# A change to a kernel

A Trainium2 kernel in raw Bass. Each change is traced through the code before it is run; then its result is given, and at the end why.

## The inputs

From the reference program:

~~~python
D_MODEL = 1024
BATCH = 1
SEQ = 128
DEPTH = 2
DEC_BATCH = 1
DEC_SEQ = 512
PAST_LEN = 128
GRID_W = 64
EPS = 1e-6
ML_HEADS = 4
ML_DIM = 64
ML_WIDTH = ML_HEADS * ML_DIM
ML_CHUNK = 128
CM_GROUPS = 4
CM_DIM = 64
CM_WIDTH = CM_GROUPS * CM_DIM
CM_CHUNK = 128
MLA_HEADS = 8
MLA_NOPE = 64
MLA_ROPE = 32
MLA_V = 64
MLA_Q_RANK = 256
MLA_KV_RANK = 256
MLA_WIDTH = MLA_HEADS * MLA_V
MLA_QBLOCK = 128
ROPE_AXIS = MLA_ROPE // 2
ROPE_THETA = 10000.0
MIX_WIDTH = ML_WIDTH + CM_WIDTH + MLA_WIDTH
IN_SPLITS = (ML_WIDTH, ML_WIDTH, ML_WIDTH, ML_WIDTH, ML_HEADS, ML_HEADS, ML_HEADS, ML_HEADS, CM_WIDTH, CM_WIDTH, MLA_Q_RANK, MLA_KV_RANK, MLA_ROPE)
IN_COLS = 4 * ML_WIDTH + 4 * ML_HEADS + 2 * CM_WIDTH + MLA_Q_RANK + MLA_KV_RANK + MLA_ROPE
PEER_HEADS = 8
PEER_NKEYS = 128
PEER_EXPERTS = PEER_NKEYS * PEER_NKEYS
PEER_DKEY = 256
PEER_TOPK = 16
PEER_TOKBLOCK = 128
kernel_name = 'hybrid_mlstm_sgu_mla_peer_diffusion_step'
~~~

The reference program's inputs, by name, type and shape:

~~~text
x_prompt: float32 [1, 128, 1024]
x_sample: float32 [1, 512, 1024]
c: float32 [1, 1024]
cache_mla_ckv: float32 [1, 2, 128, 256]
cache_mla_krope: float32 [1, 2, 128, 32]
state_mlstm_C: float32 [1, 2, 2, 4, 64, 64]
state_mlstm_n: float32 [1, 2, 2, 4, 64]
state_mlstm_m: float32 [1, 2, 2, 4]
c_ctx: float32 [1024]
norm1_g: float32 [2, 1024]
ada_w: float32 [2, 1024, 6144]
ada_b: float32 [2, 6144]
w_in: float32 [2, 1024, 2096]
mlstm_gate_b: float32 [2, 16]
cm_norm_g: float32 [2, 256]
cm_ws: float32 [2, 4, 128, 128]
cm_b: float32 [2, 4, 128]
mla_q_norm_g: float32 [2, 256]
mla_w_uq: float32 [2, 256, 768]
mla_kv_norm_g: float32 [2, 256]
mla_w_ukv: float32 [2, 256, 1024]
w_out: float32 [2, 1024, 1024]
norm2_g: float32 [2, 1024]
peer_w_q: float32 [2, 1024, 2048]
peer_subkeys: float32 [2, 2, 128, 128]
peer_u: float32 [2, 16384, 1024]
peer_v: float32 [2, 16384, 1024]
final_g: float32 [1024]
~~~

## The kernel

This version passes the check below. Parts that the changes do not touch are left out, as marked.

~~~python
import math
from contextlib import ExitStack
import numpy as np
import concourse.bass as bass
from concourse import mybir
F32 = mybir.dt.float32
F32R = mybir.dt.float32r
BF16 = mybir.dt.bfloat16
U32 = mybir.dt.uint32
ALU = mybir.AluOpType
ACT = mybir.ActivationFunctionType
AX = mybir.AxisListType
P = 128
# ... lines 14 to 16 left out
NT = 5
T = NT * P
NS = 4
EPS = 1e-6
H = 4
HD = 64
AH = 8
ROPE = 32
# ... lines 25 to 27 left out
RH = 8
TOP = 16
SLOTS = RH * TOP
NKEYS = 128
STAIRS = ((0, 1, 16, 0), (1, 3, 8, 16), (4, 4, 4, 40), (8, 8, 1, 56))
NCAND = 64
MASKED = -1e30
ROWS = 36
GB = 64
HOTS = 4
HALF = T // 2
GT = 2
TG = GT * P
TD = T - TG
# ... lines 42 to 48 left out
MK, MV, MO, CU, CV, CQ, CKV = range(7)
CMQ, CSMALL = 7, 8
R_A, R_WK, R_WIN, R_EM = range(4)
def col(ap, n):
    return ap.unsqueeze(len(ap.shape)).to_broadcast(list(ap.shape) + [n])
# ... lines 54 to 58 left out
    def sem(self, name):
        if self.cleared:
            return self.cleared.pop()
        s = self.nc.alloc_semaphore(name)
        self.sems.append(s)
        return s
def chain_of(eng, sem):
    count = [0]
    def link(ins):
        count[0] += 1
        ins.then_inc(sem, 1)
        eng.wait_ge(sem, count[0])
    return link
def build_program(nc, a, o):
    K = Counts(nc)
    ctx = ExitStack()
    def sb(name, shape, dt=F32, stack=ctx):
        return stack.enter_context(nc.sbuf_tensor(name, shape, dt))
# ... lines 77 to 79 left out
    ident = sb("ident", [P, P])
# ... lines 81 to 86 left out
    ps = ctx.enter_context(nc.psum_tensor("ps", [P, 8, 512], F32))
# ... lines 88 to 90 left out
    def normalise(act, dve, pe, which, n, first=lambda: None, between=lambda t: None):
        sh, sc = 2 * which, 2 * which + 1
        xn, places = n["x_n"], n["places"]
        if act is not None:
            def high(t):
                act.wait_ge(n["ta"], t + 1)
                act.wait_ge(n["td"], t + 1)
                act.activation(n["hi"](t), n["whole"](t), ACT.Copy).then_inc(n["hs"], 1)
            act.activation(rstd[:, 0:NT], ss[:, 0:NT], ACT.Sqrt, bias=eps_col[:, 0:1], scale=1.0 / D).then_inc(n["rt"], 1)
            first()
            for t in range(NT):
                c = 0 if t == 0 else 1
                act.wait_ge(n["tp"], t + 1)
# ... lines 104 to 113 left out
        if dve is not None:
# ... lines 115 to 117 left out
            def scaled(t):
                if t >= 2:
                    dve.wait_ge(n["tp"], t - 1)
                dve.tensor_scalar(xn[:, t % 2, :], x[:, t, :], rstd[:, t:t + 1], None,
                                  ALU.mult).then_inc(n["xn"], 1)
            def low(t):
                dve.wait_ge(n["hs"], t + 1)
                dve.tensor_tensor(n["lo"](t), n["whole"](t), n["hi"](t), ALU.subtract).then_inc(n["ls"], 1)
            scaled(0)
            for t in range(NT):
# ... lines 128 to 130 left out
                dve.wait_ge(n["tp"], t + 1)
# ... lines 132 to 141 left out
        if pe is not None:
            for t in range(NT):
# ... lines 144 to 150 left out
                ins.then_inc(n["tp"], 1)
# ... lines 152 to 162 left out
    def modulate(dve, m, rows, ring, junk, j, first=0):
        n = 2 * (j - first)
        for v in range(2):
            if n + v >= len(junk):
                dve.wait_ge(m["used"], n + v - len(junk) + 1)
            dve.tensor_tensor_reduce(junk[(n + v) % len(junk)], ring[(j - first) % len(ring)], rows[:, v, :], 1.0, 0.0,
                                     ALU.mult, ALU.add, column(j, v)).then_inc(m["used"], 1)
    def finish_modulation(dve, link, which, norm):
        shift, scale = modT[:, 2 * which, :, :], modT[:, 2 * which + 1, :, :]
        at = 4 if which == 0 else 2
# ... lines 173 to 175 left out
    def clear_counts(sems, gathered=()):
        for s in gathered:
            nc.gpsimd.wait_ge(s, 16 * (2 * GT * SLOTS // RING))
# ... lines 179 to 188 left out
    def place(at, *tensors):
        with ExitStack() as stack:
            if at:
                sb(f"below_{tensors[0][0]}", [P, at // 4], stack=stack)
            placed = [sb(name, shape, dt, stack) for name, shape, dt in tensors]
        return placed
    n1_hi, n1_lo = place(0, ("n1_hi", [P, KD, T], F32R), ("n1_lo", [P, KD, T], F32R))
    wuq, wuk, wuv, cos_sin, mixed, xn = place(
# ... lines 197 to 209 left out
    w_hi, w_lo, normT, mod_ring = place(
        117760, ("w_hi", [P, 2, KD, 256], F32R), ("w_lo", [P, 2, KD, 256], F32R),
        ("normT", [P, 2, KD], F32), ("mod_ring", [P, MOD_SLOTS, D], F32))
    w_odd, w_even = place(163520, ("w_odd", [P, KD, 256], F32), ("w_even", [P, KD, 256], F32))
    w_raw = [w_even[:, :, :], w_odd[:, :, :]]
    rowq, r_b, wsT, normg = place(117760, ("rowq", [ROWS, 4, T], F32), ("r_b", [ROWS, T], F32), ("wsT", [P, H, P], F32),
                                  ("normg", [P, 3, 256], F32))
    kT, val, wT, swT, kw, nd, dd = place(
        87040, ("kT", [QK, AH, KT * P], F32), ("val", [P, KT, 512], F32), ("wT", [P, 2, 512], F32), ("swT", [P, 2, 512], F32),
        ("kw", [P, 2, 256], F32), ("nd", [P, H, HD + 1], F32), ("dd", [P, 2, H], F32))
    (r_u, v1, sel8, maskb, ident_b, cn, dec, r_prev, r_end, r_dec, r_m, gate_b, m0, cmb, amax, qT, rot) = place(
        136000, ("r_u", [ROWS, T], F32), ("v1", [P, NT, H, HD + 1], F32), ("sel8", [ROWS, 8, P], F32), ("maskb", [P, 2, 512], BF16),
        ("ident_b", [P, P], BF16), ("cn", [P, 2, 6, 2, HD + 1], F32), ("dec", [P, 8, NT], F32), ("r_prev", [ROWS, NT], F32),
        ("r_end", [ROWS, NT], F32), ("r_dec", [ROWS, NT], F32), ("r_m", [ROWS, 1], F32), ("gate_b", [ROWS, 2], F32),
        ("m0", [ROWS, 1], F32), ("cmb", [P, H], F32), ("amax", [P, 4, 4], F32), ("qT", [P, AH, T], F32), ("rot", [P, 2, 512], F32))
    hd_hi, hd_lo, slots, h2rows, chosen, gates, base = place(
# ... lines 226 to 231 stand in the diff
        72224, ("gate1", [P, 2, D], F32), ("mix_hi", [P, KD, T], F32R), ("mix_lo", [P, KD, T], F32R),
        ("wout_hi", [P, 2, KD, 256], F32R), ("wout_lo", [P, 2, KD, 256], F32R))
    wq_hi, wq_lo, wq = place(154144, ("wq_hi", [P, 2, KD, P], F32R), ("wq_lo", [P, 2, KD, P], F32R), ("wq", [P, 3, KD, P], F32))
    hot, = place(55840, ("hot", [P, TOP, 2 * NT, SLOTS], BF16))
    pqT, topv, topf, best, pos, gsum = place(
        96800, ("pqT", [P, 2, T], F32), ("topv", [P, NT, RH, 2, TOP], F32), ("topf", [P, 2, NT, TOP, RH], BF16),
        ("best", [P, NT, RH, TOP], F32), ("pos", [P, NT, SLOTS], U32), ("gsum", [P, 2, NT, RH], F32))
# ... lines 239 to 246 stand in the diff
        ("hot1", [P, HOTS, 4, NKEYS], F32), ("hot2", [P, HOTS, 4, NKEYS], F32))
    gt, dots, dots_now, v_hi, v_lo, a_hi, a_lo, y, u_hi, u_lo, v_raw = place(
        88608, ("gt", [P, 2, NB, 4, GB], F32), ("dots", [P, GT, SLOTS], F32), ("dots_now", [P, GT, BODY * PER // GT], F32),
        ("v_hi", [P, 2, D], F32R), ("v_lo", [P, 2, D], F32R), ("a_hi", [P, 4, TD], F32R), ("a_lo", [P, 4, TD], F32R),
        ("y", [P, GT, D], F32), ("u_hi", [P, 2, KD, P], F32R), ("u_lo", [P, 2, KD, P], F32R), ("v_raw", [P, 4, D], F32))
    bwd = xn[:, :, :].rearrange("p a b -> p (a b)")[:, 0:NT * 256].rearrange("p (t e) -> p t e", t=NT)
    r_i, r_e, r_f = rowq[:, R_A, :], rowq[:, R_WK, :], rowq[:, R_WIN, :]
    def pj(t, c):
        if c in (MK, MO):
            return proj_a[:, t, (MK, MO).index(c), :]
        return proj_b[:, t, (MV, CU, CV, CQ, CKV).index(c), :]
# ... lines 258 to 267 left out
    with nc.Block() as block:
        @block.sync
        def _(sp):
            sp.dma_start(c_rows[:, :, :], a["c"].partition_broadcast(P)).then_inc(c_load0, 16)
            for i in range(len(FIRST) - 1):
# ... lines 273 to 275 left out
                if i == 2:
                    sp.dma_start(mod_bias[:, :, :], a["ada_bT"][DEPTH - 1]).then_inc(load, 16)
                    sp.dma_start(normT[:, :, :], a["normT"][DEPTH - 1]).then_inc(load, 16)
                    sp.dma_start(ident[:, :], a["ident"]).then_inc(load, 16)
# ... lines 280 to 287 left out
        def _(dve):
# ... lines 289 to 293 left out
            for j in range(2 * KD):
                if j in FIRST:
                    dve.wait_ge(first_mod["slot"][FIRST.index(j)], 16)
# ... lines 297 to 309 left out
    K.cleared = list(K.sems)
# ... lines 311 to 324 left out
    n1 = dict(tp=K.sem("n1_psum"), ta=K.sem("n1_act"), td=K.sem("n1_dve"), rt=K.sem("n1_root"),
# ... lines 326 to 330 left out
    def project(l):
        def done(c):
            return NT * (c + 1) if c < CMQ else NT * CMQ + 4 * (c - CMQ + 1)
        with nc.Block() as block:
# ... lines 335 to 360 left out
            def _(pe):
# ... lines 362 to 373 left out
                for c in range(9):
                    if c == 5:
                        pe.wait_ge(g_ready, 1)
                        pe.wait_ge(n1["ta"], NT)
                        pe.transpose(ps[0:4 * KD, 4, 0:P], gate_cols[:, :, :, :].rearrange("p a v k -> p (a v k)"), ident[:, :]).then_inc(g_psum, 1)
# ... lines 379 to 393 left out
            def _(act):
                def high_w(c):
# ... lines 396 to 400 left out
                    act.activation(w_hi[:, c % 2, :, :], w_raw[c % 2], ACT.Copy).then_inc(w_high, 1)
# ... lines 402 to 405 left out
                act.wait_ge(n1["tp"], NT)
                act.wait_ge(n1["xn"], NT)
                n = squared = 0
                for c in range(9):
                    if c == 5:
                        act.wait_ge(g_psum, 1)
                        act.activation(mod_turned[:, :], ps[0:4 * KD, 4, 0:P], ACT.Copy).then_inc(g_taken, 1)
                    for i in range(NT if c < CMQ else 4):
                        act.wait_ge(proj_psum, n + 1)
                        if c < CMQ:
                            act.activation(pj(i, c), ps[:, n % 4, 0:256], ACT.Copy).then_inc(proj_taken, 1)
                        else:
                            b, half = i // 2, i % 2
                            to, rows = (mqT, P) if c == CMQ else (smallT, QK)
                            act.activation(to[0:rows, b, half * HALF:(half + 1) * HALF], ps[0:rows, n % 4, 0:HALF],
                                           ACT.Copy).then_inc(proj_taken, 1)
                        n += 1
                        if c in (CV, CQ, CKV):
                            act.wait_ge(proj_taken, n)
                            at = 3 * i + (CV, CQ, CKV).index(c)
                            act.activation(square_junk[:, :], pj(i, c), ACT.Square, accum_out=ss[:, at:at + 1]).then_inc(sq15, 1)
# ... lines 427 to 434 left out
            def _(pool):
                for c in range(2):
                    pool.wait_ge(w_high, c + 1)
                    pool.tensor_tensor(w_lo[:, c % 2, :, :], w_raw[c % 2], w_hi[:, c % 2, :, :],
                                       ALU.subtract).then_inc(w_split, 1)
            @block.vector
            def _(dve):
# ... lines 442 to 445 left out
                def part(j):
                    dve.wait_ge(mod["slot"][j % MOD_SLOTS], 16 * (j // MOD_SLOTS + 1))
                    modulate(dve, mod, c_rows, ring, junk, j)
                    if j in LOW_W:
# ... lines 450 to 452 left out
                        dve.tensor_tensor(w_lo[:, c % 2, :, :], w_raw[c % 2], w_hi[:, c % 2, :, :],
                                          ALU.subtract).then_inc(w_split, 1)
                dve.wait_ge(c_in, 16)
                dve.wait_ge(n1["tp"], NT)
# ... lines 457 to 463 left out
                dve.sem_inc(g_ready, 1)
# ... lines 465 to 536 left out
    def mix_and_retrieve(l):
# ... lines 538 to 553 left out
        with nc.Block() as block:
            @block.sync
            def _(sp):
                sp.dma_start(cos_sin[HD:QK, :, :], a["cos_sin"]).then_inc(rows_load, 16)
                sp.dma_start(cos_sin[QK:P, 1, :], a["cos_sin"][:, 1, :]).then_inc(rows_load, 16)
# ... lines 559 to 584 left out
                    if j >= 3:
                        sp.wait_ge(wq_split, j - 2)
                    sp.dma_start(wq[:, j % 3, :, :], a["wq"][l, j]).then_inc(wq_slot[j % 3], 16)
                for j in range(3):
                    load_wq(j)
# ... lines 590 to 595 stand in the diff
                for j in range(3, 2 * RH):
                    load_wq(j)
            @block.tensor
            def _(pe):
                for t in range(NT):
# ... lines 601 to 603 left out
                    pe.transpose(ps[:, b, 0:P], pj(t, MK)[:, 0:P], ident[:, :])
                    pe.transpose(ps[:, b, P:2 * P], pj(t, MK)[:, P:2 * P], ident[:, :]).then_inc(kq_psum, 1)
# ... lines 606 to 633 left out
                for q in range(4):
                    for t in range(NT):
                        at = ((q % 2) * NT + t) * ROWS
# ... lines 637 to 665 left out
                def back(n):
# ... lines 667 to 679 left out
                    if s < NT - 1:
                        for m in range(H):
                            hp, hh = m // 2, m % 2
                            h = hh * 2 + hp
                            at = (H + hh) * (HD + 1)
# ... lines 685 to 812 left out
                def normed_turn(t):
                    b = 2 * (t % 2)
                    pe.wait_ge(n2_xn, t + 1)
                    if t >= GT:
                        pe.wait_ge(rows_back, min(t - GT + 1, GT))
# ... lines 818 to 823 left out
                def turn_back(t):
# ... lines 825 to 827 left out
                    for k in range(KD):
                        ins = pe.transpose(ps[:, b + k // 4, (k % 4) * P:(k % 4 + 1) * P], whole2(t)[:, k, :], ident[:, :])
                    ins.then_inc(rows_psum, 1)
                def query(j, half):
                    b = 4 + 2 * (j % 2) + half
                    pe.wait_ge(wq_split, j + 1)
                    if j < 2:
                        pe.wait_ge(hi_ready, (GT, NT)[half])
                        pe.wait_ge(lo_ready, (GT, NT)[half])
                        pe.wait_ge(y_taken, 4 * NT - 3 + (b - 4))
                    else:
                        pe.wait_ge(pq_taken, query_at(j - 2, half) + 1)
                    for k in range(KD):
                        for m, (wl, hl) in enumerate(PASSES):
                            ins = pe.matmul(ps[:, b, 0:(TG, TD)[half]], (wq_hi, wq_lo)[wl][:, j % 2, k, :], h_part(hl, half)[:, k, :],
# ... lines 843 to 849 stand in the diff
                    for t in range(NT):
                        b = 2 * (j % 2) + t // 4
                        ins = pe.matmul(ps[:, b, (t % 4) * P:(t % 4 + 1) * P], pqT[:, j % 2, t * P:(t + 1) * P],
                                        skT[:, j % 2, :], start=True, stop=True)
                    ins.then_inc(sc_psum, 1)
# ... lines 855 to 869 left out
                query(0, 1)
                key_scores(0)
                query(1, 1)
                for j in range(1, 2 * RH):
                    if j + 1 < 2 * RH:
# ... lines 875 to 889 stand in the diff
                    ins = act.activation(v1[:, t, :, 0:HD], pj(t, MV).rearrange("p (h e) -> p h e", h=H), ACT.Copy)
                ins.then_inc(v1_ready, 1)
                for t in range(NT):
                    act.wait_ge(kq_psum, t + 1)
                    act.activation(mkT[:, :, t * P:(t + 1) * P], ps[:, 6 + t % 2, 0:2 * P].rearrange("p (a b) -> p a b", a=2),
                                   ACT.Copy).then_inc(kq_taken, 1)
                act.wait_ge(nf_ready, 1)
                act.activation(r_e[:, :], r_e[:, :], ACT.Exp).then_inc(log_ready, 1)
# ... lines 898 to 900 left out
                for t in range(NT):
# ... lines 902 to 904 left out
                    act.activation(ckvT[:, :, kt * P:(kt + 1) * P],
                                   ps[:, 4 + t % 2, 2 * P:4 * P].rearrange("p (a b) -> p a b", a=2),
                                   ACT.Copy).then_inc(lat_taken, 1)
                for h in range(AH):
# ... lines 909 to 911 left out
                    act.activation(qT[0:QK, h, 0:P], ps[0:QK, b + 1, 0:P], ACT.Copy).then_inc(q_act, 1)
                act.wait_ge(rows_in, 1)
                act.activation(rowq[:, 1:4, :], rowq[:, 1:4, :], ACT.Exp).then_inc(rows_exp, 1)
                act.activation(r_dec[:, :], r_dec[:, :], ACT.Exp).then_inc(rows_exp, 1)
# ... lines 916 to 960 left out
                def high_wout(c):
# ... lines 962 to 964 left out
                    act.activation(wout_hi[:, c % 2, :, :], wout[c % 2], ACT.Copy).then_inc(wout_high, 1)
                def high_wq(j):
# ... lines 967 to 970 left out
                    act.activation(wq_hi[:, j % 2, :, :], wq[:, j % 3, :, :], ACT.Copy).then_inc(wq_high, 1)
# ... lines 972 to 978 left out
                def modulated(t):
                    c = 0 if t == 0 else 1
                    act.wait_ge(n2_psum, t + 1)
                    if t >= 2:
                        act.wait_ge(lo_ready, t - 1)
                        act.wait_ge(rows_psum, min(t - 1, GT))
# ... lines 985 to 988 left out
                def high(t):
                    act.wait_ge(n2_act, t + 1)
                    act.wait_ge(n2_dve, t + 1)
                    act.activation(h_tile(0, t), whole2(t), ACT.Copy).then_inc(hi_ready, 1)
# ... lines 993 to 995 left out
                for t in range(NT):
                    act.wait_ge(mt_psum, t + 1)
                    act.activation(mix_hi[:, :, t * P:(t + 1) * P], turned_mix(t), ACT.Copy).then_inc(mt_high, 1)
# ... lines 999 to 1011 left out
                act.activation(h2rows[:, 0, :], ps[:, 0:2, :].rearrange("p a b -> p (a b)"), ACT.Copy).then_inc(rows_back, 1)
                root(3)
                modulated(2)
                high(2)
                root(4)
                modulated(3)
# ... lines 1018 to 1023 stand in the diff
                    if half == 0 and 2 <= j < 2 * RH - 1:
                        high_wq(j + 1)
                    act.wait_ge(pq_psum, n + 1)
                    if j >= 2:
# ... lines 1028 to 1039 stand in the diff
                    pool.wait_ge(wout_high, c + 1)
                    pool.tensor_tensor(wout_lo[:, c % 2, :, :], wout[c % 2], wout_hi[:, c % 2, :, :],
                                       ALU.subtract).then_inc(wout_split, 1)
                def low_wq(j):
                    pool.wait_ge(wq_high, j + 1)
                    pool.tensor_tensor(wq_lo[:, j % 2, :, :], wq[:, j % 3, :, :], wq_hi[:, j % 2, :, :],
                                       ALU.subtract).then_inc(wq_split, 1)
                low_wout(0)
                low_wout(1)
                low_wq(0)
                low_wq(1)
# ... lines 1051 to 1067 stand in the diff
                dve.memset(v1[:, :, :, HD:HD + 1], 1.0).then_inc(v1_ready, 1)
                dve.memset(cn[:, :, 0, :, :], 0.0)
                dve.memset(r_b[:, :], 0.0)
                dve.memset(r_u[:, :], 0.0)
                dve.memset(r_prev[:, :], 0.0)
# ... lines 1073 to 1075 left out
                dve.tensor_scalar(r_i[:, :], smallT[0:ROWS, 0, :], gate_b[:, 0:1], None, ALU.add)
                link(dve.tensor_scalar(r_f[:, :], smallT[0:ROWS, 1, :], gate_b[:, 1:2], None, ALU.add))
# ... lines 1078 to 1080 left out
                dve.tensor_tensor(krT[HD:QK, 2 * P:], smallT[HD:QK, 0, P:], cos_sin[HD:QK, 0, :], ALU.mult)
# ... lines 1082 to 1121 left out
                dve.sem_inc(rows_in, 1)
# ... lines 1123 to 1129 left out
                for h in range(0, AH, 2):
# ... lines 1131 to 1136 left out
                    dve.sem_inc(q_turned, 1)
# ... lines 1138 to 1141 left out
                dve.sem_inc(cols_taken, 1)
# ... lines 1143 to 1156 left out
                def taken(n):
# ... lines 1158 to 1162 left out
                    dve.sem_inc(nd_taken, 1)
                    if s < NT - 1:
                        to = 5 if s == 0 else s + 1
                        for m in range(H):
# ... lines 1167 to 1169 left out
                            at = (H + hh) * (HD + 1)
# ... lines 1171 to 1184 left out
                dve.tensor_copy(kT[HD:QK, :, :], krT[HD:QK, :].unsqueeze(1).to_broadcast([ROPE, AH, KT * P])).then_inc(kr_ready, 1)
# ... lines 1186 to 1235 left out
                for n in range(SHARED, UNITS):
# ... lines 1237 to 1242 left out
                    if 0 <= t < NT and n % 2 == 1:
                        link(dve.tensor_tensor(mixed[:, t, 0:256], mixed[:, t, 0:256], bwd[:, t, :], ALU.add))
                        link(dve.tensor_tensor(mixed[:, t, 0:256], mixed[:, t, 0:256], proj_a[:, t, 1, :], ALU.mult))
                        dve.sem_inc(ml_done, 1)
                finish(UNITS - 1)
                for t in range(NT):
                    dve.wait_ge(mt_high, t + 1)
                    dve.tensor_tensor(mix_lo[:, :, t * P:(t + 1) * P], turned_mix(t), mix_hi[:, :, t * P:(t + 1) * P],
                                      ALU.subtract).then_inc(mt_low, 1)
                dve.wait_ge(g1_load, 16)
                def mixed_in(n):
# ... lines 1254 to 1257 left out
                    dve.sem_inc(y_taken, 1)
                    dve.tensor_tensor(x[:, t, span], x[:, t, span], y_gated[:, n % 2, :], ALU.add).then_inc(x_mixed[c], 1)
# ... lines 1260 to 1263 left out
                def modulated(t):
                    c = 0 if t == 0 else 1
                    dve.wait_ge(n2_psum, t + 1)
                    if t >= 2:
                        dve.wait_ge(lo_ready, t - 1)
                        dve.wait_ge(rows_psum, min(t - 1, GT))
# ... lines 1270 to 1273 left out
                def low(t):
                    dve.wait_ge(hi_ready, t + 1)
                    dve.tensor_tensor(h_tile(1, t), whole2(t), h_tile(0, t), ALU.subtract).then_inc(lo_ready, 1)
# ... lines 1277 to 1317 left out
                    for t in range(NT):
                        dve.wait_ge(top_step, second[t])
                        left_read[name, t] = counted(dve.max_index(i(t)[:, 8:16], v(t)[:, 8:16], left(t)))
                def pairs(h):
                    dve.wait_ge(cand_ready, h + 1)
# ... lines 1323 to 1329 stand in the diff
                    dve.wait_ge(sc_psum, j + 1)
                    top16(lambda t: ps[:, b + t // 4, (t % 4) * P:(t % 4 + 1) * P], lambda t: topv[:, t, h, half, :],
                          lambda t: topi[:, t, h, half, :], lambda t: rest1[:, t, :], "rest1")
                    dve.wait_ge(top_step, step[0])
# ... lines 1334 to 1349 stand in the diff
                link(dve.tensor_copy(posw[:, 2, :, :].rearrange("p t (s h) -> p t s h", **by_rank),
                                     pos[:, :, :].rearrange("p t (h s) -> p t s h", **by_rank)))
                link(dve.tensor_copy(posw[:, 0:2, :, :].rearrange("p n t (s h) -> p (n t) s h", **by_rank),
                                     pos12[:, :, :, :].rearrange("p n t (h s) -> p (n t) s h", **by_rank)))
                eighth, fourth, whole, start = (posw[:, n, :, :] for n in range(4))
                i_at, j_at = posf[:, 0, :, :], posf[:, 1, :, :]
                link(dve.tensor_scalar(eighth, eighth, -1.0, 0.0, ALU.add, ALU.max))
                link(dve.scalar_tensor_tensor(fourth, fourth, -6.0, eighth, ALU.add, ALU.max))
                link(dve.scalar_tensor_tensor(i_at, whole, -48.0, fourth, ALU.add, ALU.max))
                dve.tensor_scalar(eighth, i_at, 8.0, 8.0, ALU.mult, ALU.add)
                link(dve.tensor_scalar(fourth, i_at, 4.0, 24.0, ALU.mult, ALU.add))
                link(dve.scalar_tensor_tensor(eighth, i_at, 16.0, eighth, ALU.mult, ALU.min))
# ... lines 1362 to 1395 stand in the diff
        if t < GT:
            return h_part(hl, 0)[:, :, t * P:(t + 1) * P]
        return h_part(hl, 1)[:, :, (t - GT) * P:(t - GT + 1) * P]
    def whole2(t):
        return norm2[:, t % 2, :].rearrange("p (k s) -> p k s", k=KD)
    out_order = [(c, t) for c in range(2) for t in range(NT)] + [
        (2, 0), (2, 1), (2, 2), (3, 0), (3, 1), (2, 3), (3, 2), (2, 4), (3, 3), (3, 4)]
    queries = [(0, 0), (1, 0), (0, 1), (1, 1)] + [(j, half) for j in range(2, 2 * RH) for half in range(2)]
    def query_at(j, half):
        return queries.index((j, half))
    d_load = K.sem("d_load")
# ... lines 1407 to 1417 left out
    sc_psum = K.sem("sc_psum")
    sc_taken = K.sem("sc_taken")
    d_chain = K.sem("d_chain")
    gate_in = K.sem("gate_in")
    gate_exp = K.sem("gate_exp")
# ... lines 1423 to 1434 stand in the diff
    u_in = [K.sem(f"u_in{i}") for i in range(4)]
    row_in = [K.sem(f"row_in{i}") for i in range(RING)]
    staged = K.sem("staged")
    hots_ready = K.sem("hots_ready")
# ... lines 1439 to 1445 left out
    def gather(pool, n):
        table, m = ("u_rows", n) if n < GT * SLOTS else ("v_rows", n - GT * SLOTS)
# ... lines 1448 to 1450 left out
    def gate_matrices(l):
        quads = GB // 4
        turns = NB // 2
        with nc.Block() as block:
# ... lines 1455 to 1465 left out
            def _(dve):
                dve.wait_ge(e_load, 16)
                dve.sem_inc(staged, 1)
                with dve.Fori(0, turns) as i:
                    dve.tensor_copy(stage[:, :, :], slots[:, :, bass.ds(i * (2 * GB), 2 * GB)]).then_inc(staged, 1)
# ... lines 1471 to 1485 left out
            def _(pool):
# ... lines 1487 to 1491 left out
                with pool.Fori(0, turns) as i:
                    pool.wait_ge(staged, i + 2)
                    for q in range(2 * quads):
                        pool.wait_ge(hots_used, i * (2 * quads) + q + 1)
                        pool.sem_inc(pool_quads, 1)
# ... lines 1497 to 1501 left out
            def _(pe):
                pe.sem_inc(hots_used, HOTS)
# ... lines 1504 to 1514 left out
            def _(act):
                act.sem_inc(gm_taken, 8)
                act.sem_inc(gm_stored[0], 16)
                act.sem_inc(gm_stored[1], 16)
                act.wait_ge(e_load, 16)
                with act.Fori(0, turns) as i:
                    def gather(n):
# ... lines 1522 to 1525 left out
                        act.activation(gmat[:, 1 - b, :, q * 4:(q + 1) * 4], ps[:, n % 8, :].rearrange("p (t k) -> p k t", t=4),
                                       ACT.Copy).then_inc(gm_taken, 1)
# ... lines 1528 to 1538 left out
    K.cleared = list(mixer_sems)
# ... lines 1540 to 1560 left out
    late_sems = u_in + row_in + gm_stored + [g_load] + [
        s for s in mixer_sems if s not in K.cleared] + K.sems[K.sems.index(gm_stored[1]) + 1:]
# ... lines 1563 to 1565 left out
    def experts(l):
        with nc.Block() as block:
# ... lines 1568 to 1600 left out
            def _(pe):
                pe.sem_inc(hid_psum, 2)
                pe.sem_inc(out_psum, 4)
# ... lines 1604 to 1637 left out
            def _(act):
                def high_u(g, b):
                    act.wait_ge(u_in[b % 4], g * 32 + b // 4 * 16 + 16)
                    act.wait_ge(hid_psum, g * BODY + b + 1)
                    act.activation(u_hi[:, b % 2, :, :], u_raw[:, b % 4, :, :], ACT.Copy).then_inc(u_high, 1)
                def high_v(g, b):
                    act.wait_ge(v_in[b % 4], g * 32 + b // 4 * 16 + 16)
                    act.wait_ge(out_psum, g * BODY + b + 3)
                    act.activation(v_hi[:, b % 2, :], v_raw[:, b % 4, :], ACT.Copy).then_inc(v_high, 1)
                def body(g, last=False):
                    for b in range(BODY):
                        act.wait_ge(hid_psum, g * BODY + b + 3)
                        act.activation(ps[:, b % 2, 0:TD], ps[:, b % 2, 0:TD], ACT.Gelu_apprx_tanh).then_inc(hid_act, 1)
# ... lines 1651 to 1654 left out
                        act.activation(a_hi[:, b % 4, :], ps[:, b % 2, 0:TD], ACT.Copy).then_inc(a_high, 1)
# ... lines 1656 to 1677 left out
            def _(dve):
                link = chain_of(dve, f_chain)
                def low_u(g, b):
                    dve.wait_ge(u_high, g * BODY + b + 1)
                    dve.tensor_tensor(u_lo[:, b % 2, :, :], u_raw[:, b % 4, :, :], u_hi[:, b % 2, :, :],
                                      ALU.subtract).then_inc(u_split, 1)
# ... lines 1684 to 1686 left out
                def gate(g, b):
                    dve.wait_ge(g_in[b // 4], g * 16 + 16)
                    dve.wait_ge(hid_act, g * BODY + b + 1)
                    at = ps[:, b % 2, 0:TD].rearrange("p (b t) -> p b t", t=GB)
                    dve.tensor_tensor(at, at, gt[:, b // 4, :, b % 4, :], ALU.mult).then_inc(gated, 1)
                def low_a(g, b):
                    dve.wait_ge(a_high, g * BODY + b + 1)
                    dve.tensor_tensor(a_lo[:, b % 4, :], ps[:, b % 2, 0:TD], a_hi[:, b % 4, :], ALU.subtract).then_inc(a_ready, 1)
                def low_v(g, b):
                    dve.wait_ge(v_high, g * BODY + b + 1)
                    dve.tensor_tensor(v_lo[:, b % 2, :], v_raw[:, b % 4, :], v_hi[:, b % 2, :], ALU.subtract).then_inc(v_split, 1)
                def dot(g, m):
                    row = picked_rows[:, m % RING, :]
                    dve.wait_ge(row_in[m % RING], g * (16 * BODY * PER // RING) + m // RING * 16 + 16)
                    dve.tensor_tensor_reduce(row, row, h2rows[:, m % GT, :], 1.0, 0.0, ALU.mult, ALU.add,
                                             dots_now[:, m % GT, m // GT:m // GT + 1]).then_inc(row_used, 1)
                def weigh(g, m):
                    row, to = picked_rows[:, m % RING, :], y[:, m % GT, :]
                    dve.wait_ge(row_in[m % RING], g * (16 * BODY * PER // RING) + m // RING * 16 + 16)
                    dve.wait_ge(row_used, g * (BODY * PER) + m - GT + 1)
                    dve.scalar_tensor_tensor(to, row, dots_now[:, m % GT, m // GT:m // GT + 1], to, ALU.mult, ALU.add).then_inc(row_used, 1)
# ... lines 1708 to 1737 left out
                for t in range(NT):
                    which = gate2[:, (0 if t == 0 else 1), :]
                    if t < GT:
                        add = y[:, t, :]
                        link(dve.tensor_tensor(add, add, which, ALU.mult))
                    else:
                        add = picked_rows[:, t % 2, :]
                        dve.wait_ge(out_tile, t - GT + 1)
                        at = 2 + 2 * (t - GT)
                        link(dve.tensor_tensor(add, ps[:, at:at + 2, :].rearrange("p a b -> p (a b)"), which, ALU.mult))
                    dve.tensor_tensor(x[:, t, :], x[:, t, :], add, ALU.add).then_inc(x_done, 1)
# ... lines 1749 to 1756 left out
    with nc.Block() as block:
# ... lines 1758 to 1768 left out
        def _(dve):
            dve.wait_ge(f_sq, 1)
            dve.wait_ge(f_load, 16)
            dve.reciprocal(rstd[:, 0:NT], rstd[:, 0:NT]).then_inc(f_norm, 1)
# ... lines 1773 to 1777 left out
def constants():
    f = np.float32
    eye = np.eye(P, dtype=f)
    s, t = np.arange(P)[:, None], np.arange(P)[None, :]
    maskb = np.stack([np.where(s <= t, 0.0, MASKED), np.where(s >= t, 0.0, MASKED)], axis=1).astype(f)
    sel8 = np.zeros((ROWS, 8, P), f)
    for d in range(2):
        for h in range(H):
            sel8[32 * d + h, d * H + h] = 1.0
    grid_w, axis = 64, ROPE // 2
    freqs = (f(10000.0) ** (-np.arange(0, axis, 2, dtype=f) / f(axis))).astype(f)
    position = np.arange(NS * P)
    row, column = (position // grid_w).astype(f), (position % grid_w).astype(f)
    ang = np.concatenate([row[None] * freqs[:, None]] * 2 + [column[None] * freqs[:, None]] * 2).astype(f)
    sign = np.where(np.arange(ROPE) % axis < axis // 2, -1.0, 1.0).astype(f)[:, None]
# ... lines 1793 to 1799 stand in the diff
    n, d, c = w.shape
    return np.ascontiguousarray(w.reshape(n, d // P, P, c // width, width).transpose(0, 3, 2, 1, 4))
def modulation_order(w):
    own = w[:, [2, 5, 3, 4]]
    following = np.roll(w, -1, axis=0)[:, [0, 1]]
    return np.concatenate([own, following], axis=1)
def lay_out(x_prompt, x_sample, c, cache_mla_ckv, cache_mla_krope, state_mlstm_C, state_mlstm_n, state_mlstm_m,
            c_ctx, norm1_g, ada_w, ada_b, w_in, mlstm_gate_b, cm_norm_g, cm_ws, cm_b, mla_q_norm_g, mla_w_uq,
            mla_kv_norm_g, mla_w_ukv, w_out, norm2_g, peer_w_q, peer_subkeys, peer_u, peer_v, final_g):
    f = np.float32
# ... lines 1810 to 1815 left out
    for at, gates, keys in ((0, (0, 8), kr), (QK, (4, 12), kr[..., ROPE_SWAP])):
# ... lines 1817 to 1872 left out
~~~

## The check

Each version is built for the chip and then run in the instruction-level simulator with its race detector on. The run must end, and the outputs must be finite and agree with the reference within bounds. A version can fail by a data race, a semaphore race, a deadlock, NaN or inf, wrong values, a read of memory that it has not written, or a refusal by the build. The simulator fills memory that was never written with NaN and refuses most reads of bytes that still belong to an earlier tile. The race detector takes semaphore waits and drains, with what follows from them, as order. Queue order serves between TensorE's matmuls and transposes, except in the row-tile case below; on another engine it does not order a compute instruction's write after an earlier compute instruction's read, whatever the distance. It also counts as data races, when nothing orders them, two engines on one PSUM bank and 32-partition quadrant, reads included; two matmuls from different row tiles of one tiling mode into one bank and quadrant; and two Pool instructions in which different Q7 cores both read or both write the same 16 partitions, the cores being counted from each operand's start partition. A wait on an engine's compute instruction covers its earlier compute instructions. Most reads of SBUF or PSUM bytes last written under another tensor's name are refused, padding included.

## Change 1, to the kernel above

~~~diff
--- before.py
+++ after.py
@@ -226,6 +226,7 @@
         0, ("hd_hi", [P, KD, TD], F32R), ("hd_lo", [P, KD, TD], F32R), ("slots", [P, 3, TD], F32), ("h2rows", [P, GT, D], F32),
         ("chosen", [P, GT, SLOTS], U32), ("gates", [P, GT, SLOTS], F32), ("base", [P, 1], F32))
     skT, y_gated = place(24576, ("skT", [P, 2, NKEYS], F32), ("y_gated", [P, 2, 256], F32))
+    units2, = place(37376, ("units2", [P, 2, P], BF16))
     hg_hi, hg_lo, xn2, norm2 = place(39456, ("hg_hi", [P, KD, TG], F32R), ("hg_lo", [P, KD, TG], F32R), ("xn2", [P, 2, D], F32),
                                      ("norm2", [P, 2, D], F32))
     gate1, mix_hi, mix_lo, wout_hi, wout_lo = place(
@@ -239,8 +240,9 @@
     topi, rest1, rest, cand = place(
         115040, ("topi", [P, NT, RH, 2, TOP], U32), ("rest1", [P, NT, NKEYS], F32), ("rest", [P, NT, NCAND], F32),
         ("cand", [P, 2, NT, NCAND], F32))
-    pos12, posw, posf = place(115040, ("pos12", [P, 2, NT, SLOTS], U32), ("posw", [P, 4, NT, SLOTS], BF16),
-                              ("posf", [P, 2, NT, SLOTS], BF16))
+    pos12, posw, posf, shares = place(
+        126560, ("pos12", [P, 2, NT, SLOTS], U32), ("posw", [P, 4, NT, SLOTS], BF16), ("posf", [P, 2, NT, SLOTS], BF16),
+        ("shares", [P, NT - GT, SLOTS], F32))
     picked_rows, u_raw = place(39456, ("picked_rows", [P, RING, D], F32), ("u_raw", [P, 4, KD, P], F32))
     gmat, iota, stage, hot1, hot2 = place(
         88608, ("gmat", [P, 2, NKEYS, GB], F32), ("iota", [P, NKEYS], F32), ("stage", [P, 3, 2 * GB], F32),
@@ -590,6 +592,7 @@
                 sp.wait_ge(mt_psum, NT)
                 sp.dma_start(skT[:, :, :], a["skT"][l]).then_inc(d_load, 16)
                 sp.dma_start(base[:, :], a["base"][l]).then_inc(d_load, 16)
+                sp.dma_start(units2[:, :, :], a["units2"]).then_inc(d_load, 16)
                 for c in range(2, 4):
                     sp.wait_ge(wout_split, c - 1)
                     sp.dma_start(wout[c % 2], a["w_out"][l, c]).then_inc(wout_slot[c % 2], 16)
@@ -843,7 +846,7 @@
                                             start=(k == 0 and m == 0), stop=(k == KD - 1 and m == 2))
                     ins.then_inc(pq_psum, 1)
                 def key_scores(j):
-                    pe.wait_ge(d_load, 32)
+                    pe.wait_ge(d_load, 48)
                     pe.wait_ge(pq_taken, query_at(j, 1) + 1)
                     if j >= 2:
                         pe.wait_ge(sc_taken, j - 1)
@@ -875,15 +878,20 @@
                         query(j + 1, 0)
                         query(j + 1, 1)
                     key_scores(j)
-                for t in range(GT, NT):
-                    pe.wait_ge(picked, 1)
-                    pe.wait_ge(gate_done, 1)
-                    if t >= GT + 2:
-                        pe.wait_ge(slot_taken, t - GT - 1)
-                    b = 6 + t % 2
-                    pe.transpose(ps[:, b, 0:P], keysel[:, 0, t, :], ident[:, :])
-                    pe.transpose(ps[:, b, P:2 * P], keysel[:, 1, t, :], ident[:, :])
-                    pe.transpose(ps[:, b, 2 * P:3 * P], shares[:, t, :], ident[:, :]).then_inc(slot_psum, 1)
+                for r in range(TOP):
+                    pe.wait_ge(hot_times, r + 1)
+                    for half in range(2):
+                        for t in range(GT, NT):
+                            ins = pe.matmul(ps[:, half, (t - GT) * P:(t - GT + 1) * P], hot[:, r, half * NT + t, :], units2[:, 1, :],
+                                            start=(r == 0 and t == GT), stop=(r == TOP - 1 and t == NT - 1))
+                        ins = pe.matmul(ps[:, 3, 0:TG], units2[:, half, :], hot[:, r, half * NT:half * NT + GT, :],
+                                        start=(r == 0 and half == 0), stop=(r == TOP - 1 and half == 1))
+                    if r == TOP // 2:
+                        pe.wait_ge(gate_done, 1)
+                        for t in range(NT - GT):
+                            tp = pe.transpose(ps[:, 2, t * P:(t + 1) * P], shares[:, t, :], ident[:, :])
+                        tp.then_inc(shares_psum, 1)
+                ins.then_inc(picked, 1)
             @block.scalar
             def _(act):
                 for t in range(NT):
@@ -1018,6 +1026,13 @@
                 high(3)
                 modulated(4)
                 high(4)
+                def rank_keys(j):
+                    h, half = j // 2, j % 2
+                    act.wait_ge(sc_taken, j + 1)
+                    act.activation(topf[:, half, :, :, h], topi[:, :, h, half, :], ACT.Copy).then_inc(topf_ready, 1)
+                def gate_exps(h):
+                    act.wait_ge(gate_in, h + 1)
+                    act.activation(best[:, :, h, :], best[:, :, h, :], ACT.Exp).then_inc(gate_exp, 1)
                 for n, (j, half) in enumerate(queries):
                     if n == 3:
                         high_wq(2)
@@ -1028,12 +1043,19 @@
                         act.wait_ge(sc_psum, j - 1)
                     act.activation(pqT[:, j % 2, half * TG:TG + half * TD], ps[:, 4 + 2 * (j % 2) + half, 0:(TG, TD)[half]],
                                    ACT.Copy).then_inc(pq_taken, 1)
-                act.wait_ge(gate_in, 1)
-                act.activation(best[:, :, :, :], best[:, :, :, :], ACT.Exp).then_inc(gate_exp, 1)
-                for t in range(GT, NT):
-                    act.wait_ge(slot_psum, t - GT + 1)
-                    act.activation(slots[:, :, (t - GT) * P:(t - GT + 1) * P], ps[:, 6 + t % 2, 0:3 * P].rearrange("p (a b) -> p a b", a=3),
-                                   ACT.Copy).then_inc(slot_taken, 1)
+                    if half == 1 and j >= 3:
+                        rank_keys(j - 3)
+                        if j % 2 == 1 and j >= 9:
+                            gate_exps((j - 9) // 2)
+                for j in range(2 * RH - 3, 2 * RH):
+                    rank_keys(j)
+                for h in range(RH - 4, RH):
+                    gate_exps(h)
+                act.wait_ge(shares_psum, 1)
+                act.activation(slots[:, 2, :], ps[:, 2, 0:TD], ACT.Copy)
+                act.wait_ge(picked, 1)
+                act.activation(slots[:, 0, :], ps[:, 0, 0:TD], ACT.Copy)
+                act.activation(slots[:, 1, :], ps[:, 1, 0:TD], ACT.Copy)
             @block.gpsimd
             def _(pool):
                 def low_wout(c):
@@ -1051,17 +1073,30 @@
                 low_wout(2)
                 low_wout(3)
                 low_wq(2)
+                plink = chain_of(pool, pool_chain)
+                def below_best(h):
+                    pool.wait_ge(pairs_done, h + 1)
+                    plink(pool.tensor_copy(gsum[:, 0, :, h:h + 1], best[:, :, h, 0:1]))
+                    pool.tensor_tensor(best[:, :, h, :], best[:, :, h, :], gsum[:, 0, :, h:h + 1].to_broadcast([P, NT, TOP]),
+                                       ALU.subtract).then_inc(gate_in, 1)
                 for h in range(RH):
                     for j in range(2 * h + 3, min(2 * h + 5, 2 * RH)):
                         low_wq(j)
+                    if h >= 2:
+                        below_best(h - 2)
                     pool.wait_ge(sc_taken, 2 * h + 2)
-                    if h >= 2:
-                        pool.wait_ge(cand_used, h - 1)
                     for i, ni, nj, at in STAIRS:
                         ins = pool.tensor_tensor(cand[:, h % 2, :, at:at + ni * nj].rearrange("p t (i j) -> p t i j", j=nj),
                                                  col(topv[:, :, h, 0, i:i + ni], nj),
                                                  topv[:, :, h, 1, 0:nj].unsqueeze(2).to_broadcast([P, NT, ni, nj]), ALU.add)
                     ins.then_inc(cand_ready, 1)
+                below_best(RH - 2)
+                below_best(RH - 1)
+                pool.wait_ge(gate_sums, 1)
+                pool.tensor_tensor(gates[:, :, :].rearrange("p t (s h) -> p t h s", h=RH), best[:, 0:GT, :, :],
+                                   col(gsum[:, 1, 0:GT, :], TOP), ALU.mult)
+                pool.tensor_tensor(shares[:, :, :].rearrange("p t (s h) -> p t h s", h=RH), best[:, GT:NT, :, :],
+                                   col(gsum[:, 1, GT:NT, :], TOP), ALU.mult).then_inc(gate_done, 1)
             @block.vector
             def _(dve):
                 link = chain_of(dve, b_chain)
@@ -1323,7 +1358,7 @@
                     top16(lambda t: cand[:, h % 2, t, :], lambda t: best[:, t, h, :],
                           lambda t: pos[:, t, h * TOP:(h + 1) * TOP], lambda t: rest[:, t, :], "rest")
                     dve.wait_ge(top_step, step[0])
-                    dve.sem_inc(cand_used, 1)
+                    dve.sem_inc(pairs_done, 1)
                 for j in range(2 * RH):
                     h, half = j // 2, j % 2
                     b = 2 * (j % 2)
@@ -1334,16 +1369,7 @@
                     dve.sem_inc(sc_taken, 1)
                     if half == 1 and h >= 1:
                         pairs(h - 1)
-                for half in range(2):
-                    ins = dve.tensor_copy(topf[:, half, :, :, :], topi[:, :, :, half, :].rearrange("p t h r -> p t r h"))
-                link(ins)
                 pairs(RH - 1)
-                link(dve.tensor_copy(gsum[:, 0, :, :].rearrange("p t h -> p (t h)"),
-                                     best[:, :, :, 0:1].rearrange("p t h s -> p (t h s)")))
-                link(dve.tensor_tensor(best[:, :, :, :].rearrange("p t h s -> p (t h) s"),
-                                       best[:, :, :, :].rearrange("p t h s -> p (t h) s"),
-                                       col(gsum[:, 0, :, :].rearrange("p t h -> p (t h)"), TOP), ALU.subtract))
-                dve.sem_inc(gate_in, 1)
                 dve.tensor_scalar(pos12[:, 0, :, :], pos[:, :, :], 3, None, ALU.logical_shift_right)
                 dve.tensor_scalar(pos12[:, 1, :, :], pos[:, :, :], 2, None, ALU.logical_shift_right)
                 by_rank = dict(h=RH, s=TOP)
@@ -1362,34 +1388,22 @@
                 link(dve.scalar_tensor_tensor(fourth, i_at, 48.0, fourth, ALU.add, ALU.min))
                 link(dve.tensor_tensor(start, eighth, fourth, ALU.min))
                 link(dve.tensor_tensor(j_at, whole, start, ALU.subtract))
+                dve.wait_ge(gate_exp, RH)
+                link(dve.tensor_reduce(gsum[:, 0, :, :].rearrange("p t h -> p (t h)"),
+                                       best[:, :, :, :].rearrange("p t h s -> p (t h) s"), AX.X, ALU.add))
+                dve.reciprocal(gsum[:, 1, :, :], gsum[:, 0, :, :]).then_inc(gate_sums, 1)
                 flat = posf[:, :, :, :].rearrange("p a t s -> p (a t) s")
                 for r in range(TOP):
                     dve.tensor_scalar(hot[:, r, :, :], flat, float(r), None, ALU.is_equal).then_inc(hot_ready, 1)
+                dve.wait_ge(topf_ready, 2 * RH)
                 for r in range(TOP):
-                    at = hot[:, r, :, :].rearrange("p n (s h) -> p n s h", h=RH)
+                    spots = hot[:, r, :, :].rearrange("p n (s h) -> p n s h", h=RH)
                     dve.wait_ge(hot_ready, r + 1)
-                    dve.tensor_tensor(at, at, topf[:, :, :, r, :].rearrange("p a t h -> p (a t) h").unsqueeze(2).to_broadcast([P, 2 * NT, TOP, RH]),
+                    dve.tensor_tensor(spots, spots, topf[:, :, :, r, :].rearrange("p a t h -> p (a t) h").unsqueeze(2).to_broadcast([P, 2 * NT, TOP, RH]),
                                       ALU.mult).then_inc(hot_times, 1)
-                dve.wait_ge(gate_exp, 1)
-                link(dve.tensor_reduce(gsum[:, 0, :, :].rearrange("p t h -> p (t h)"),
-                                       best[:, :, :, :].rearrange("p t h s -> p (t h) s"), AX.X, ALU.add))
-                link(dve.reciprocal(gsum[:, 1, :, :], gsum[:, 0, :, :]))
-                link(dve.tensor_tensor(shares.rearrange("p t (s h) -> p t h s", h=RH), best[:, :, :, :],
-                                       col(gsum[:, 1, :, :], TOP), ALU.mult))
-                dve.sem_inc(gate_done, 1)
-                dve.tensor_copy(gates[:, :, :], shares[:, 0:GT, :])
-                dve.wait_ge(hot_times, TOP)
-                for n in (8, 4, 2):
-                    link(dve.tensor_tensor(hot[:, 0:n, :, :], hot[:, 0:n, :, :], hot[:, n:2 * n, :, :], ALU.add))
-                dve.tensor_tensor(keysel.rearrange("p h t s -> p (h t) s"), hot[:, 0, :, :], hot[:, 1, :, :], ALU.add).then_inc(picked, 1)
+                dve.wait_ge(d_load, 48)
                 dve.wait_ge(picked, 1)
-                dve.wait_ge(d_load, 32)
-                link(dve.scalar_tensor_tensor(index, keysel[:, 0, 0:GT, :], float(NKEYS), keysel[:, 1, 0:GT, :], ALU.mult, ALU.add))
-                dve.tensor_scalar(chosen[:, :, :], index, base[:, 0:1], None, ALU.add)
-    keysel = pqT[:, :, :].rearrange("p a b -> p (a b)").rearrange("p (h t s) -> p h t s", t=NT, h=2)
-    topv_flat = topv[:, :, :, :, :].rearrange("p t h a s -> p (t h a s)")
-    shares = topv_flat[:, 0:NT * SLOTS].rearrange("p (t s) -> p t s", t=NT)
-    index = topv_flat[:, NT * SLOTS:NT * SLOTS + TG].rearrange("p (t s) -> p t s", t=GT)
+                dve.tensor_scalar(chosen[:, :, :], ps[:, 3, 0:TG].rearrange("p (t s) -> p t s", t=GT), base[:, 0:1], None, ALU.add)
     def h_part(hl, g):
         return ((hg_hi, hg_lo) if g == 0 else (hd_hi, hd_lo))[hl]
     def h_tile(hl, t):
@@ -1423,12 +1437,14 @@
     gate_done = K.sem("gate_done")
     top_step = K.sem("top_step")
     cand_ready = K.sem("cand_ready")
-    cand_used = K.sem("cand_used")
+    pairs_done = K.sem("pairs_done")
+    pool_chain = K.sem("pool_chain")
+    topf_ready = K.sem("topf_ready")
+    gate_sums = K.sem("gate_sums")
+    shares_psum = K.sem("shares_psum")
     hot_ready = K.sem("hot_ready")
     hot_times = K.sem("hot_times")
     picked = K.sem("picked")
-    slot_psum = K.sem("slot_psum")
-    slot_taken = K.sem("slot_taken")
     rows_psum = K.sem("rows_psum")
     rows_back = K.sem("rows_back")
     e_load = K.sem("e_load")
@@ -1793,7 +1809,7 @@
     cos_sin = np.stack([np.cos(ang), np.sin(ang) * sign], axis=1).astype(f)
     bf16 = mybir.dt.np(BF16)
     return {
-        "ident": eye, "ident_b": eye.astype(bf16), "maskb": np.tile(maskb, (1, 1, H)).astype(bf16), "sel8": sel8, "cos_sin": cos_sin,
+        "ident": eye, "units2": np.stack([NKEYS * eye, eye], axis=1).astype(bf16), "ident_b": eye.astype(bf16), "maskb": np.tile(maskb, (1, 1, H)).astype(bf16), "sel8": sel8, "cos_sin": cos_sin,
         "iota": np.tile(np.arange(NKEYS, dtype=f), (P, 1)),
     }
 def blocks(w, width):
~~~

### Trace

1. Hunks in order.
- `units2` [P,2,P] BF16 is placed at 37376.
- `pos12`, `posw`, `posf` move from 115040 to 126560, and `shares` [P,3,128] F32 joins them.
- SP adds a third DMA on `d_load`, and `key_scores` waits 48.
- PE drops the six-bank transposes. It now runs matmuls on `hot` into banks 0, 1 and 3, and transposes `shares` into bank 2; semaphores `hot_times`, `gate_done`, `shares_psum`, `picked`.
- ACT adds `rank_keys` and `gate_exps` inside the query loop, and three copies into `slots`.
- Pool adds `below_best`, `gates` and `shares`; semaphores `pool_chain`, `pairs_done`, `gate_in`, `gate_sums`, `gate_done`.
- DVE loses the topf copy, the subtract, the shares product and the hot tree. It gains waits on `gate_exp`, `topf_ready`, `d_load` and `picked`.
- Aliases `keysel`, `topv_flat`, `shares`, `index` go. Three semaphores go, five come. `constants()` gains `units2`.

2. Bytes near `units2`. `hd_hi` 8*384*4 = 12288, `hd_lo` to 24576, `slots` 4608 to 29184, `h2rows` 8192 to 37376, `chosen` to 38400, `gates` to 39424, `base` to 39428 (padded 39456). `units2` takes 37376 to 37888, inside `chosen`. Can `chosen` be written while PE still reads `units2`? The only printed write of `chosen` here follows `dve.wait_ge(picked, 1)`, and `picked` is attached to the last matmul. `h2rows` ends exactly at 37376, so ACT's row copies do not touch it. No overlap survives in time.

3. Earlier tenants of 37376. The DMA follows `sp.wait_ge(mt_psum, NT)`, as do the `skT` and `base` loads. The exact place of `mixed` and `xn` is left out. If the four weight and angle tensors end at 20480, `mixed` covers these bytes and the transposes counted by `mt_psum` were its last readers. That base is not printed, so this remains a small residual.

4. Bytes of the moved group. `pos12` 5120 to 131680, `posw` 5120 to 136800, `posf` 2560 to 139360, `shares` 1536 to 140896. `cand` ends at 115040+5120+2560+1280+2560 = 126560, so the group starts just above it. `topi` is thus free for ACT's late `rank_keys`. The range lies in `wout_hi` (121376 to 137760) and `wout_lo` (to 154144). Are PE's reads of those finished? DVE took the output projection from PSUM before the retrieval, so DVE's `pos12` writes follow those matmuls. Pool writes `shares` after `gate_sums` from DVE, which carries the same order. `wq_hi` starts at 154144, beyond the range.

5. `d_load`: three DMAs of 16 make 48, and both printed waits ask 48, so no partial count can pass them. PE reads `units2` long after `key_scores(0)` waited. The source is `np.stack([128*eye, eye], axis=1)`, shape [128,2,128] bf16, matching the tile. How `a["units2"]` is declared is left out.

6. ACT's index trips. At half 1: j=3 gives `rank_keys(0)`, j=9 gives `rank_keys(6)` and `gate_exps(0)`, j=15 gives `rank_keys(12)` and `gate_exps(3)`. The tail gives ranks 13 to 15 and exps 4 to 7. Totals are 16 for `topf_ready` and 8 for `gate_exp`, equal to the DVE waits 2*RH and RH.

7. Does ACT's new waiting close a cycle? `rank_keys(j-3)` needs `sc_taken` >= j-2, from DVE's top16 of score j-3. PE issued `key_scores(j-3)` before query j-1, whose output ACT has already taken. Middle trip, ACT at j=9: `gate_exps(0)` needs `gate_in` 1. Pool gives it at h=2 after `low_wq(7)`, `low_wq(8)` and `pairs_done` 1. `high_wq(8)` was issued by ACT at j=7, and pairs(0) follows DVE's j=3. At j=15, `gate_exps(3)` needs Pool's h=5, after `low_wq(14)`; `high_wq(14)` came at ACT's j=13. `pairs_done` 4 follows DVE's j=9. Each dependency points to earlier work.

8. Pool against DVE. At iteration h Pool waits `pairs_done` h-1, then `sc_taken` 2h+2. DVE increments `sc_taken` for j=2h+1 before entering `pairs(h-1)`, which needs `cand_ready` h from Pool's previous iteration. At h=7, `below_best(5)` needs `pairs_done` 6, from DVE after j=13. Score 15 needs only queries 14 and 15, split by then. The tail calls 6 and 7 follow `pairs(6)` and `pairs(7)`. No cycle.

9. `cand_used` is gone: is `cand[h % 2]` protected? `below_best(h-2)` waits `pairs_done, h-1`, the same count at the same place in the DVE stream, after `dve.wait_ge(top_step, step[0])`. The cover is equivalent.

10. `best` and `gsum`. DVE finishes `best[:, :, h, :]` before `pairs_done`. Pool copies its column into `gsum[:, 0]`, waits through `plink`, and subtracts with `gate_in`. ACT's Exp waits `gate_in` h+1. DVE's reduce overwrites `gsum[:, 0]` after `gate_exp` 8, which follows every Pool subtract. The reduce is linked before the reciprocal, and Pool multiplies after `gate_sums`, carried by the reciprocal's completion. All Pool operands start at partition 0, so core slices agree. None is in PSUM, which the Trainium skill's PSUM page forbids to GpSimd.

11. DVE's removed links. `pairs(RH-1)` ends with a `top_step` wait, so `pos` is complete for the shifts. The first link, on `posw[:, 2]`, comes after both `pos12` writes and covers them before the next copy. `topf` is read only after `topf_ready` 16. `topi` was settled before `sc_taken`.

12. PSUM banks. Key scores used 0/1 for even j and 2/3 for odd. PE's first matmul waits `hot_times` 1, after all DVE top16 reads. ACT reads bank 2 after `shares_psum` while PE continues on 0, 1 and 3. Banks 0, 1 (ACT) and 3 (DVE) are read after `picked`. No two engines share a bank at once.

13. Accumulation: are three column groups in bank 0 harmed by one start? At r=0, t=2 has start and clears the bank. t=3 and t=4 have no start, find bits clear, and overwrite. From r=1 all add. This is the idiom that the Trainium skill's PSUM page gives for groups on disjoint columns of one bank. Bank 3 starts once at r=0, half=0 and takes 32 matmuls. Bank 2 holds only transposes, so their flags disturb none of the others.

14. Values. `hot[r].T @ eye` summed over r is the transposed key. Keys up to 127 are exact in bf16. Bank 3 holds 128*key1 + key2, at most 16383, exact in fp32, then base is added into U32. `gates` and `shares` keep the (s h) order. `shares` index t here is 0..2, matching `best[:, GT:NT]`, and slots columns match t-GT.

15. The end of PE's stream. At r=8 PE waits `gate_done`. Pool needs only `gate_sums`, issued by DVE before both hot loops. `tp` carries `shares_psum`, while `ins` remains the last bank 3 matmul at r=15, half=1, so `picked` covers all. `slots[:, 2]` is at 27648 to 29184, clear of `skT` and `y_gated`. Rows 0 and 1 overlay them only after `picked`.

16. Operands: the bank 3 matmul has a moving pattern [P,2,128] against an output of 256 columns. Element counts agree, within one bank; the builder's shape test is not printed. ACT's Copy from U32 to BF16 is likewise not contradicted by the Trainium skill. Net two more semaphores; their clearing lines are left out.

17. Weighing: no race, cycle or value fault follows from the printed lines. The riskiest new access is `units2` living inside `chosen`, closed by `dve.wait_ge(picked, 1)`. Residuals are the unseen earlier tenant of 37376 and the matmul's 3-D moving shape. The forecast is a pass.

Verdict before the run: it passes the check (chance of passing: 83 in 100).

### Result

The version passed the check. It also gave the right result on a Trainium2 chip.

## Why change 1 passed

A near version read memory that it had not written, or went out of bounds:

~~~text
RuntimeError: Attempt to read data for sbuf tensor units2 (id: 99) accessed memory that's potentially conflicting with
  - slots (line 76, 
~~~

From that version to this one:

~~~diff
--- before.py
+++ after.py
@@ -226,5 +226,6 @@
         0, ("hd_hi", [P, KD, TD], F32R), ("hd_lo", [P, KD, TD], F32R), ("slots", [P, 3, TD], F32), ("h2rows", [P, GT, D], F32),
         ("chosen", [P, GT, SLOTS], U32), ("gates", [P, GT, SLOTS], F32), ("base", [P, 1], F32))
-    skT, y_gated, units2 = place(24576, ("skT", [P, 2, NKEYS], F32), ("y_gated", [P, 2, 256], F32), ("units2", [P, 2, P], BF16))
+    skT, y_gated = place(24576, ("skT", [P, 2, NKEYS], F32), ("y_gated", [P, 2, 256], F32))
+    units2, = place(37376, ("units2", [P, 2, P], BF16))
     hg_hi, hg_lo, xn2, norm2 = place(39456, ("hg_hi", [P, KD, TG], F32R), ("hg_lo", [P, KD, TG], F32R), ("xn2", [P, 2, D], F32),
                                      ("norm2", [P, 2, D], F32))
~~~

`units2` has no bytes of its own, so a tensor that it overlays must not be written between its load and PE's last read of it. It is placed at 37376 to 37888, inside `chosen` (37376 to 38400). The printed write of `chosen` follows `dve.wait_ge(picked, 1)`, and `ins.then_inc(picked, 1)` sits on the last matmul that reads `units2`.

In the near version `units2` follows `skT` (1024 bytes) and `y_gated` (2048) from 24576, so it covers 27648 to 28160. `slots[:, 2, :]` covers 27648 to 29184. ACT writes that row after `shares_psum`, which PE raises at r = 8, while the matmuls of r = 9 to 15 still read `units2`. Rows 0 and 1 of `slots` end at 27648 and wait for `picked`.

The message names the read of `units2` and `slots`. The pair is likely a later matmul and the row 2 copy, since no instruction is shown. The deciding rule is the check's: most reads of SBUF or PSUM bytes last written under another tensor's name are refused. Addresses and order come from the code. The near version on a chip: not run, though its overwrite would be real there.

The trace in hindsight. Steps 2 and 17 decided it: `units2` inside `chosen`, held by `picked`. Step 15 placed `slots[:, 2]` from 27648, the very bytes the near version got wrong, and cleared `skT` and `y_gated`.

Step 1 is false in "six-bank transposes": `b = 6 + t % 2` uses two banks, 6 and 7. Step 1 is also wrong that DVE gains waits on `gate_exp`, `d_load` and `picked`: the version before had `dve.wait_ge(gate_exp, 1)`, `dve.wait_ge(d_load, 32)` and `dve.wait_ge(picked, 1)`, so only the wait on `topf_ready` is on a new semaphore, and the others change count or place. Nothing rested on either slip. These numbers recount correctly: 126560, 140896, 16383, the 32 matmuls in bank 3, and 16 and 8 increments.

Step 3 rested on a guess about left-out placements (20480). Steps 5 and 16 left open the declaration of `units2`, the 3-D moving operand and the semaphore clears. The pass settles these for the simulator, and the separate chip run gave right results.

To carry over. When a small constant is overlaid on a tensor written later, compute the byte range of each row and check that the row's writer waits for the constant's last reader, not for a signal raised midway through the reading loop.
